# A change to a kernel

A Trainium2 kernel in raw Bass for eight cores. Each change is traced through the code before it is run; then its result is given, and at the end why.

## The inputs

From the reference program:

~~~python
D_MODEL = 1024
BATCH = 1
SEQ = 512
DEPTH = 1
N_META = 16
CHUNK = 64
PAD = CHUNK - N_META
M_HEADS = 4
R_HEADS = 4
HEAD_DIM = D_MODEL // (M_HEADS + R_HEADS)
M_WIDTH = M_HEADS * HEAD_DIM
R_WIDTH = R_HEADS * HEAD_DIM
MIX_WIDTH = M_WIDTH + R_WIDTH
PROJ_WIDTH = 4 * M_WIDTH + 4 * R_WIDTH + 2 * M_HEADS
PEER_HEADS = 8
PEER_KEYS = 128
PEER_EXPERTS = PEER_KEYS * PEER_KEYS
PEER_TOPK = 16
PEER_QDIM = 256
PEER_TOKEN_BLOCK = 256
ROPE_BASE = 10000.0
EPS = 1e-6
kernel_name = "hymba_mlstm_retnet_peer_block"
F32 = jnp.float32
_drawn_inputs = setup_inputs
def setup_inputs(seed: int = 0) -> dict:
    key = jax.random.key(seed)
    ks = jax.random.split(key, 16)
    nrm = jax.random.normal
    x = nrm(ks[0], (BATCH, SEQ, D_MODEL), F32)
    meta_tokens = nrm(ks[1], (N_META, D_MODEL), F32)
    norm1_w = 1.0 + 0.01 * nrm(ks[2], (DEPTH, D_MODEL), F32)
    w_in = nrm(ks[3], (DEPTH, D_MODEL, PROJ_WIDTH), F32) * D_MODEL ** -0.5
    i_bias = 0.1 * nrm(ks[4], (DEPTH, M_HEADS), F32)
    f_bias = jnp.linspace(3.0, 6.0, M_HEADS, dtype=F32)[None, :] + 0.01 * nrm(ks[5], (DEPTH, M_HEADS), F32)
    gate_bias = jnp.concatenate([i_bias, f_bias], axis=-1)
    m_norm_w = 1.0 + 0.01 * nrm(ks[6], (DEPTH, M_WIDTH), F32)
    r_norm_w = 1.0 + 0.01 * nrm(ks[7], (DEPTH, R_WIDTH), F32)
    w_out = nrm(ks[8], (DEPTH, MIX_WIDTH, D_MODEL), F32) * MIX_WIDTH ** -0.5
    norm2_w = 1.0 + 0.01 * nrm(ks[9], (DEPTH, D_MODEL), F32)
    peer_w_query = nrm(ks[10], (DEPTH, D_MODEL, PEER_HEADS * PEER_QDIM), F32) * D_MODEL ** -0.5
    peer_sub_keys = nrm(ks[11], (DEPTH, 2, PEER_KEYS, PEER_QDIM // 2), F32) * (PEER_QDIM // 2) ** -0.5
    peer_w_down = nrm(ks[12], (DEPTH, PEER_EXPERTS, D_MODEL), F32) * D_MODEL ** -0.5
    peer_w_up = nrm(ks[13], (DEPTH, PEER_EXPERTS, D_MODEL), F32) * PEER_HEADS ** -0.5
    final_norm_w = 1.0 + 0.01 * nrm(ks[14], (D_MODEL,), F32)
    return {"x": x, "meta_tokens": meta_tokens, "norm1_w": norm1_w, "w_in": w_in,
            "gate_bias": gate_bias, "m_norm_w": m_norm_w, "r_norm_w": r_norm_w, "w_out": w_out,
            "norm2_w": norm2_w, "peer_w_query": peer_w_query, "peer_sub_keys": peer_sub_keys,
            "peer_w_down": peer_w_down, "peer_w_up": peer_w_up, "final_norm_w": final_norm_w}
def setup_inputs(seed=0):
    import zlib
    import numpy as np
    out = dict(_drawn_inputs(seed))
    spreads = {}
    factors = {'m_norm_w': 23.843, 'r_norm_w': 41.726, 'norm2_w': 21.29, 'final_norm_w': 33.123}
    for name, (base, spread) in spreads.items():
        noise = np.random.default_rng([zlib.crc32(name.encode()), seed]).standard_normal(out[name].shape)
        drawn = base * np.exp(spread * noise) if base else spread * noise
        out[name] = __import__('jax').numpy.asarray(drawn.astype(out[name].dtype))
    for name, factor in factors.items():
        out[name] = (out[name] * factor).astype(out[name].dtype)
    return out
~~~

## The kernel

This version passes the check below. Parts that the changes do not touch are left out, as marked.

~~~python
import math
from contextlib import ExitStack
import concourse.bass as bass
from concourse import mybir
F32 = mybir.dt.float32
F32R = mybir.dt.float32r
F16 = mybir.dt.float16
BF16 = mybir.dt.bfloat16
U32 = mybir.dt.uint32
ALU = mybir.AluOpType
ACT = mybir.ActivationFunctionType
AX = mybir.AxisListType
CORES = 8
P = 128
D = 1024
KD = D // P
SEQ = 512
META = 16
PAD = 16
TOK = PAD + META + SEQ
NQ = SEQ // CORES
MH, RH = 4, 4
NH = MH + RH
HQ = MH * NQ
PH = 8
PAIRS = PH // 2
TOPK = 16
TOP8 = 8
NKEY = 128
EPS = 1e-6
# ... lines 31 to 33 left out
KT = len(ROWS)
# ... lines 35 to 41 left out
S_AT = [(7, 0), (4, 0), (4, HQ), (5, 0), (5, HQ)]
S_ORDER = [1, 2, 3, 4, 0]
KHALF = TOK // 2
NORM_OF = [KT - 1] + list(range(KT - 1))
F_ROW = 32
G_ROWS = 2 * F_ROW
G_FIRST = TOK // 2
RING = 6
# ... lines 50 to 56 stand in the diff
C_IOTA = C_MASK + 2 * NQ
# ... lines 58 to 72 stand in the diff
    with ctx:
        def sb(name, shape, dt=F32, scope=ctx):
            return scope.enter_context(nc.sbuf_tensor(name, shape, dt))
        def sem(name):
            return ctx.enter_context(nc.semaphore(name))
        def share_place(name, *groups):
            made, most = [], 0
            for group in groups:
                with ExitStack() as region:
                    made += [sb(n, shape, dt, region) for n, shape, dt in group]
                most = max(most, sum(math.prod(shape[1:]) * (2 if dt in (F16, BF16) else 4) for n, shape, dt in group))
            sb(name, [P, -(-most // 4)])
            return made
        raw = sb("raw", [P, RING, D])
        ident = sb("ident", [P, P])
        consts = sb("consts", [P, C_END])
        keys_t = sb("keys_t", [P, 2, NKEY])
        head_gain = sb("head_gain", [P, NH])
        sums = sb("sums", [P, 16])
# ... lines 92 to 100 stand in the diff
            with ExitStack() as region:
                xf = sb("xf", [P, KT, D], scope=region)
# ... lines 103 to 106 left out
            with ExitStack() as region:
                with ExitStack() as inner:
                    natural = sb("natural", [P, 2, MH, P], scope=inner)
# ... lines 110 to 116 left out
                pm_h = sb("pm_h", [P, KT, HQ], F32R, region)
                pm_l = sb("pm_l", [P, KT, HQ], F32R, region)
# ... lines 119 to 139 stand in the diff
        tv = sb("tv", [P, TOPK])
        ti = sb("ti", [P, TOPK], U32)
# ... lines 142 to 145 left out
        expd = sb("expd", [P, PAIRS, TOPK])
        den = sb("den", [P, PAIRS, 2])
# ... lines 148 to 159 stand in the diff
        qrot = sb("qrot", [P, HQ])
        tmp = sb("tmp", [P, 2, HQ])
# ... lines 162 to 164 left out
        hx = sb("hx", [P, 2, HQ])
        hsq = sb("hsq", [P, 2, HQ])
        ps = ctx.enter_context(nc.psum_tensor("ps", [P, 8, 512], F32))
        x_loaded = [sem(f"x_loaded{t}") for t in range(KT)]
        w_loaded = [sem(f"w_loaded{u}") for u in range(RING)]
# ... lines 170 to 177 stand in the diff
        wg_hi, wg_lo, g_mm, g_an, g_ln, g_u, g_fl, bc_done = (sem(n) for n in ("wg_hi", "wg_lo", "g_mm", "g_an", "g_ln", "g_u", "g_fl", "bc_done"))
        ones_ready, d_pre, d_exp, d_mask, floor_ready = (sem(n) for n in ("ones_ready", "d_pre", "d_exp", "d_mask", "floor_ready"))
        q_ready, qp_done, qp_hi, qp_lo, rot_ready = (sem(n) for n in ("q_ready", "qp_done", "qp_hi", "qp_lo", "rot_ready"))
        s_done, p_ready, p_hi, p_lo, sr_done, pr_ready, pr_hi, pr_lo = (sem(n) for n in ("s_done", "p_ready", "p_hi", "p_lo", "sr_done", "pr_ready", "pr_hi", "pr_lo"))
# ... lines 182 to 195 stand in the diff
        def norm_banks(n):
            b = 2 * (n % 2)
            return ps[:, b:b + 2, :].rearrange("p b (k c) -> p (b k) c", c=P)
        def own_twice(b):
            ks = slice(b * KD // 2, (b + 1) * KD // 2)
            return xq[:, ks, :, :], norm_banks(0)[:, ks, OWN0:OWN0 + NQ].unsqueeze(2).broadcast_to([P, KD // 2, 2, NQ])
        def tile_cols(t):
            return slice(T0[t], T0[t] + ROWS[t])
# ... lines 204 to 219 stand in the diff
            return ap[:, 2 * b:2 * b + 2, :].rearrange("p k n -> p (k n)")
        @block.sync
        def _(sp):
            def load_block(b):
                n = ring_use(b)
                if n >= RING:
# ... lines 226 to 232 stand in the diff
                sp.dma_start(raw[:, n % RING, :], w_blocks[b, :, :]).then_inc(w_loaded[n % RING], 16)
            def load_tokens(t):
                sp.dma_start(xf[0:ROWS[t], t, :], x_keys[tile_cols(t), :]).then_inc(x_loaded[t], 16)
# ... lines 236 to 261 left out
            sp.dma_start(fgain[:, :], final_gain).then_inc(res_loaded, 16)
            for b in range(B_OM + RING, B_VR + 2):
                load_block(b)
            sp.wait_ge(den_done, 1)
# ... lines 266 to 278 stand in the diff
        @block.gpsimd
        def _(pool):
# ... lines 281 to 300 left out
            last = prob[:, KT - 1, :]
            nc.gpsimd.affine_select(out=per_head(last), in_=per_head(last), compare_op=ALU.is_ge, fill=0.0, base=OWN0,
# ... lines 303 to 315 stand in the diff
                    pool.wait_ge(routed, 2 * i + k // TOP8 + 1)
                if n >= GRING:
                    pool.wait_ge(added, n - GRING + 1)
# ... lines 319 to 322 left out
        def _(act):
            own = [0]
            def link(ins):
                own[0] += 1
                ins.then_inc(act_step, 1)
                act.wait_ge(act_step, own[0])
# ... lines 329 to 342 left out
            def once(ap):
                return ap.rearrange("p (h q) -> p h q", q=2 * NQ)[:, :, 0:NQ]
# ... lines 345 to 406 left out
            def high_weights(*js):
                for j in js:
                    b = B_OM + j
# ... lines 410 to 427 stand in the diff
                high_weights(j + 1)
                copy_rows(g, 1)
# ... lines 430 to 457 left out
            rows_and_weights(2, 12)
            act.wait_ge(folded, 3)
# ... lines 460 to 520 stand in the diff
            def expert_diagonal(i, k):
# ... lines 522 to 526 left out
                if n >= DRING:
# ... lines 528 to 537 stand in the diff
                    if 1 <= i < PAIRS - 1 and k == 2:
# ... lines 539 to 545 stand in the diff
            act.wait_ge(f_dve, 1)
            nc.scalar.dma_start(out[:, 512:D], hg[NQ:P, 0:512]).then_inc(stored, 16)
        @block.vector
        def _(dve):
            own = [0]
# ... lines 551 to 555 left out
            def link(ins):
                step(ins)
                behind()
# ... lines 559 to 646 left out
            def weigh_scores(weights, ready):
                for t in S_ORDER:
                    bank, at = S_AT[t]
                    r = ROWS[t]
                    ins = nc.vector.scalar_tensor_tensor(prob[0:r, t, :], ps[0:r, bank, at:at + HQ], SCALE, weights[0:r, t, :], ALU.mult, ALU.mult)
# ... lines 652 to 658 left out
            def low_pa(g, b):
                dve.wait_ge(pa_hi, 4 * g + b + 1)
                low, bank = bank_tiles(b, 1)
                high, _ = bank_tiles(b, 0)
                nc.vector.tensor_tensor(low, bank, high.bitcast(F32), ALU.subtract).then_inc(pa_lo, 1)
            def low_weights(j):
                dve.wait_ge(w_hi, j + 1)
                nc.vector.tensor_tensor(split_place(j)[:, 1, :], raw[:, (B_OM + j) % RING, :], split_place(j)[:, 0, :].bitcast(F32),
# ... lines 667 to 673 stand in the diff
                dve.wait_ge(mean_done, g + 1)
                nc.vector.tensor_tensor(hx[:, g, :], hx[:, g, :], ps[:, 4 + g, 0:HQ], ALU.subtract).then_inc(xc_ready, 1)
                dve.wait_ge(xc_ready, g + 1)
                scale = gains(0) if g == 0 else per_head(og[:, 1, :])
                step(nc.vector.tensor_tensor(per_head(tmp[:, g, :]), per_head(hx[:, g, :]), scale, ALU.mult))
# ... lines 679 to 691 stand in the diff
            weigh_scores(prob, p_ready)
# ... lines 693 to 731 left out
            dve.wait_ge(o_ready, 2)
# ... lines 733 to 760 stand in the diff
                par = i % 2
                first, second = slice(0, TOP8), slice(TOP8, TOPK)
# ... lines 763 to 801 left out
            def dot(i, k):
                n = gather_at(i, k)
                dve.wait_ge(gathered[n % GRING], 16 * (n // GRING + 1))
                nc.vector.scalar_tensor_tensor(rows[:, n % GRING, 0, :], rows[:, n % GRING, 0, :], 1.0, hg[:, :], ALU.mult, ALU.mult,
                                               accum_out=dots[:, i, k:k + 1]).then_inc(dotted, 1)
            def gate_mask(i):
# ... lines 808 to 810 left out
                if i >= 2:
                    dve.wait_ge(diag_ready, (i - 1) * TOPK)
# ... lines 813 to 828 stand in the diff
                    if i < PAIRS - 1 and k == (2 if i == 0 else 5):
# ... lines 830 to 835 left out
        def _(pe):
            def three(out_ap, stat, mov, first=True, last=True):
                for i, (s_, m_) in enumerate(((stat[0], mov[0]), (stat[0], mov[1]), (stat[1], mov[0]))):
                    ins = nc.tensor.matmul(out_ap, s_, m_, start=first and i == 0, stop=last and i == 2)
# ... lines 840 to 845 stand in the diff
                pe.wait_ge(w_loaded[n % RING], 16 * (n // RING + 1))
                return raw[:, n % RING, :]
# ... lines 848 to 984 left out
            def mean(g):
                pe.wait_ge(x_ready, g + 1)
                nc.tensor.matmul(ps[:, 4 + g, 0:HQ], consts[:, C_MEAN:C_MEAN + P], hx[:, g, :], start=True, stop=True).then_inc(mean_done, 1)
            def variance(g):
                pe.wait_ge(sq_ready, g + 1)
                nc.tensor.matmul(ps[:, 4 + g, HQ:2 * HQ], consts[:, C_MEAN:C_MEAN + P], hsq[:, g, :], start=True, stop=True).then_inc(var_done, 1)
# ... lines 991 to 1015 left out
                fold(1, 4, 0)
# ... lines 1017 to 1119 stand in the diff
            nc.tensor.matmul(ps[:, 7, 0:1], consts[:, C_MASK:C_MASK + 2 * NQ], sums[:, KT + 2:KT + 3], start=True, stop=True).then_inc(y_summed, 1)
def shape_constants(np):
    f32 = np.float32
    consts = np.zeros((P, C_END), f32)
    half = P // 2
# ... lines 1125 to 1129 left out
    ret = np.zeros((P, KT, RH, NQ), f32)
# ... lines 1131 to 1135 left out
    gate_consts, rope = [], []
# ... lines 1137 to 1148 left out
        rope.append(np.stack([np.cos(ang), sin], axis=1).astype(f32))
    return consts, ret.reshape(P, KT, HQ), gate_consts, rope
def kernel(x, meta_tokens, norm1_w, w_in, gate_bias, m_norm_w, r_norm_w, w_out, norm2_w,
# ... lines 1152 to 1155 left out
    def columns(w):
        w = np.asarray(w)
        n = w.shape[1] // P
        return w.reshape(KD, P, n, P).transpose(2, 1, 0, 3).reshape(n, P, D)
    def gate_rows(g):
        rows = np.zeros(g.shape[:-1] + (G_ROWS,), g.dtype)
        rows[..., :MH] = g[..., :MH]
        rows[..., F_ROW:F_ROW + MH] = g[..., MH:]
        return rows
    w_in0 = np.asarray(w_in)[0]
# ... lines 1166 to 1173 stand in the diff
        "w_gates": gate_rows(w_in0[:, 4 * (MH + RH) * P:]).reshape(KD, P, G_ROWS).transpose(1, 0, 2),
# ... lines 1175 to 1181 stand in the diff
        "consts": consts,
        "ret": ret,
# ... lines 1184 to 1188 left out
    for c in range(CORES):
        front = np.zeros((PAD + NQ * (CORES - 1 - c), D), x0.dtype)
# ... lines 1191 to 1197 stand in the diff
    out = nc.dram_tensor("out_dram", (NQ, D), F32, kind="ExternalOutput").ap()
    mixer_peer_kernel(nc, *(args["in_" + n] for n in (
# ... lines 1200 to 1203 left out
~~~

## The check

Each version is built for the chip and then run in the instruction-level simulator with its race detector on. The run must end, and the outputs must be finite and agree with the reference within bounds. A version can fail by a data race, a semaphore race, a deadlock, NaN or inf, wrong values, a read of memory that it has not written, or a refusal by the build. The simulator fills memory that was never written with NaN and refuses most reads of bytes that still belong to an earlier tile. The race detector takes semaphore waits and drains, with what follows from them, as order. Queue order serves between TensorE's matmuls and transposes, except in the row-tile case below; on another engine it does not order a compute instruction's write after an earlier compute instruction's read, whatever the distance. It also counts as data races, when nothing orders them, two engines on one PSUM bank and 32-partition quadrant, reads included; two matmuls from different row tiles of one tiling mode into one bank and quadrant; and two Pool instructions in which different Q7 cores both read or both write the same 16 partitions, the cores being counted from each operand's start partition. A wait on an engine's compute instruction covers its earlier compute instructions. Most reads of SBUF or PSUM bytes last written under another tensor's name are refused, padding included.

## Change 1, to the kernel above

~~~diff
--- before.py
+++ after.py
@@ -50,7 +50,6 @@
 B_QM, B_QR, B_KM, B_KR, B_OM, B_VM, B_OR, B_VR, B_WO = range(0, 36, 4)
 B_PQ = B_WO + NH
 B_END = B_PQ + 4 * PAIRS
-MIXED = 4
 SPLITS = 4
 C_MEAN, C_ONE = 0, P
 C_MASK = 2 * P
@@ -58,15 +57,16 @@
 C_END = C_IOTA + TOPK
 GRING = 9
 DRING = 4
+LATE = range(B_PQ - 2, B_PQ)
 FIRST = range(B_PQ, B_PQ + 4)
 FINAL = range(FIRST.stop + RING, B_END)
-FIRST_SLOT = 10
+FIRST_SLOT = 14
 def gather_at(i, k):
     return i * TOPK + k
 def blocks_used(b):
-    return b + 1 if b < B_KR else b + 1 - (FIRST.stop - B_KR)
+    return b + 1 if b < B_KR else b + 1 - (B_WO - B_KR)
 def ring_use(b):
-    return b if b < B_PQ else None if b in FIRST or b in FINAL else b - len(FIRST)
+    return b if b < LATE.start else None if b in LATE or b in FIRST or b in FINAL else b - len(LATE) - len(FIRST)
 def mixer_peer_kernel(nc, x_keys, x_own_in, w_blocks, w_gates, gate_bias, head_gains, gain1_in, gain2_in, final_gain,
                       keys_in, ident_in, consts_in, gate_consts, rope_in, ret_in, w_experts, out):
     ctx = ExitStack()
@@ -92,9 +92,9 @@
         rstd = sb("rstd", [P, 8])
         xt_h, xt_l, w_split, pq_final = share_place("xt_place", [("xt_h", [P, KD, TOK], F32R), ("xt_l", [P, KD, TOK], F32R)],
                                                     [("w_split", [P, SPLITS, 2, D], F32R)], [("pq_final", [P, len(FINAL), D], F32)])
-        wk_h, wk_l, gain2, h_res, hg, fgain = share_place(
+        wk_h, wk_l, gain2, h_res, h_gained, fgain, hg = share_place(
             "wk_place", [("wk_h", [P, 2, D], F32R), ("wk_l", [P, 2, D], F32R)],
-            [("gain2", [P, D], F32), ("h_res", [P, D], F32), ("hg", [P, D], F32), ("fgain", [P, D // 2], F32)])
+            [(n, [P, D // 2], F32) for n in ("gain2", "h_res", "h_gained", "fgain")] + [("hg", [P, D], F32)])
         with ExitStack() as mixer_rows:
             xn_h = sb("xn_h", [P, KT, D], F32R, mixer_rows)
             xn_l = sb("xn_l", [P, KT, D], F32R, mixer_rows)
@@ -119,21 +119,18 @@
         with ExitStack() as region:
             rows = sb("rows", [P, GRING, 2, D], scope=region)
         with ExitStack() as region:
-            wo_split = sb("wo_split", [P, MH, 2, D], F32R, region)
+            wo_late = sb("wo_late", [P, len(LATE), D], scope=region)
         with ExitStack() as region:
-            sb("before_split", [P, FIRST_SLOT, D], scope=region)
-            pq_split = sb("pq_split", [P, 2, len(FIRST), D], F32R, region)
-        with ExitStack() as region:
-            sb("before_first", [P, FIRST_SLOT + len(FIRST), D], scope=region)
+            sb("before_first", [P, FIRST_SLOT, D], scope=region)
             pq_first = sb("pq_first", [P, len(FIRST), D], scope=region)
         sb("row_place", [P, 2 * KT * D + max(4 * TOK + 5 * KT * HQ, (KT + 2) * D + 3 * KD * G_ROWS)])
-        (qp_h, qp_l, paT, gmask, diag, junk2, qx, sc, sc_rest, cand, cand_rest, eq, pick, query_rows) = share_place(
+        (qp_h, qp_l, paT, gmask, diag, junk2, query_rows, qx, sc, sc_rest, cand, cand_rest, eq, pick) = share_place(
             "qp_place", [("qp_h", [P, KD, HQ], F32R), ("qp_l", [P, KD, HQ], F32R)],
             [("paT", [P, KD, MH, 2, NQ], F32R)],
-            [("gmask", [P, 2, TOPK, NQ], F32), ("diag", [P, DRING, NQ], F32), ("junk2", [P, D], BF16), ("qx", [P, 2, 2 * P], F32), ("sc", [P, 2, 2, NKEY], F32),
+            [("gmask", [P, 2, TOPK, NQ], F32), ("diag", [P, DRING, NQ], F32), ("junk2", [P, D // 2], BF16),
+             ("query_rows", [P, 2, 2 * P], F32), ("qx", [P, 2, 2 * P], F32), ("sc", [P, 2, 2, NKEY], F32),
              ("sc_rest", [P, 2, NKEY], F32), ("cand", [P, TOPK, TOPK], F32), ("cand_rest", [P, TOPK * TOPK], F32),
-             ("eq", [P, 2, 2 * TOP8, TOPK], F16), ("pick", [P, 2, 2 * TOP8, TOPK], F16)],
-            [("query_rows", [P, 2, 2, P], F32)])
+             ("eq", [P, 2, 2 * TOP8, TOPK], F16), ("pick", [P, 2, 2 * TOP8, TOPK], F16)])
         topv = sb("topv", [P, 2, TOPK])
         topi = sb("topi", [P, 2, TOPK], U32)
         topf = sb("topf", [P, 2, TOPK], F16)
@@ -148,12 +145,12 @@
         dots = sb("dots", [P, PAIRS, TOPK])
         acts = sb("acts", [P, PAIRS, TOPK])
         gates = sb("gates", [P, PAIRS, TOPK])
-        ret, y_l = share_place("ret_place", [("ret", [P, KT, HQ], F32)], [("y_l", [P, NH, 2, NQ], F32R)])
-        rope, xt2 = share_place("rope_place", [("rope", [P, 2, TOK], F32)], [("xt2", [P, KD, P], F32)])
-        xq, xo, xp = share_place("xq_place", [("xq", [P, KD, 2, NQ], F32)], [("xo", [P, KD, 2, NQ], F32R)], [("xp", [P, KD, 2, NQ], F32R)])
+        ret = sb("ret", [P, KT, HQ])
+        rope, xt2 = share_place("rope_place", [("rope", [P, 2, TOK], F32)], [("xt2", [P, KD // 2, 2, NQ], F32)])
+        xq, xo = share_place("xq_place", [("xq", [P, KD, 2, NQ], F32)], [("xo", [P, KD, 2, NQ], F32R)])
         ones_r = sb("ones_r", [P, P], F32R)
         gb = sb("gb", [G_ROWS, 1])
-        gconst, y_h = share_place("gconst_place", [("gconst", [MH, TOK + MH * P], F32)], [("y_h", [P, NH, 2, NQ], F32R)])
+        gconst, y = share_place("gconst_place", [("gconst", [MH, TOK + MH * P], F32)], [("y", [P, NH, NQ], F32)])
         own_rows = sb("own_rows", [MH, 2, NQ])
         u_col = sb("u_col", [P, KT, MH])
         qT = sb("qT", [P, 2, HQ])
@@ -170,8 +167,8 @@
         gathered = [sem(f"gathered{s}") for s in range(GRING)]
         first_loaded, wg_loaded, const_loaded, table_loaded = (sem(n) for n in ("first_loaded", "wg_loaded", "const_loaded", "table_loaded"))
         res_loaded, stored = sem("res_loaded"), sem("stored")
-        pq_loaded, xo_ready, w_hi, w_lo_pool, w_lo_dve, w_spent, nat_hi, nat_ready, folded, yh_ready = (
-            sem(n) for n in ("pq_loaded", "xo_ready", "w_hi", "w_lo_pool", "w_lo_dve", "w_spent", "nat_hi", "nat_ready", "folded", "yh_ready"))
+        pq_loaded, late_loaded, xo_ready, w_hi, w_lo_pool, w_lo_dve, w_spent, nat_hi, nat_ready, folded = (
+            sem(n) for n in ("pq_loaded", "late_loaded", "xo_ready", "w_hi", "w_lo_pool", "w_lo_dve", "w_spent", "nat_hi", "nat_ready", "folded"))
         w_used, k_hi, k_lo, k_done, k_turned = (sem(n) for n in ("w_used", "k_hi", "k_lo", "k_done", "k_turned"))
         act_step, dve_step = sem("act_step"), sem("dve_step")
         nt_r, nt_xn, nt_tr, nt_hi, nt_lo, own_xn, own_tr, xq_act, xq_dve, xn_hi, xn_split = (sem(n) for n in ("nt_r", "nt_xn", "nt_tr", "nt_hi", "nt_lo", "own_xn", "own_tr", "xq_act", "xq_dve", "xn_hi", "xn_split"))
@@ -182,14 +179,14 @@
         den_done, den_read, pa_done, pa_hi, pa_lo = (sem(n) for n in ("den_done", "den_read", "pa_done", "pa_hi", "pa_lo"))
         o_ready, x_ready, mean_done, xc_ready, sq_ready, var_done, hr_ready, y_ready = (
             sem(n) for n in ("o_ready", "x_ready", "mean_done", "xc_ready", "sq_ready", "var_done", "hr_ready", "y_ready"))
-        op_done, hg_ready, h_ready, n2_tr, xt2_ready = (sem(n) for n in ("op_done", "hg_ready", "h_ready", "n2_tr", "xt2_ready"))
+        hg_ready, h_ready, n2_tr, xt2_ready = (sem(n) for n in ("hg_ready", "h_ready", "n2_tr", "xt2_ready"))
         final_loaded, y_done = sem("final_loaded"), sem("y_done")
-        pq_hi, pq_lo_pool, pq_lo_dve, xp_hi, xp_ready, q_turned = (sem(n) for n in ("pq_hi", "pq_lo_pool", "pq_lo_dve", "xp_hi", "xp_ready", "q_turned"))
+        q_left, q_right, q_turned, doubled, hg_doubled = (sem(n) for n in ("q_left", "q_right", "q_turned", "doubled", "hg_doubled"))
         sc_cut, top_known, qx_ready, sc_done, sc_ready, sc_used = (sem(n) for n in ("sc_cut", "top_known", "qx_ready", "sc_done", "sc_ready", "sc_used"))
         dist_ready, exp_ready, routed, dotted, gated, diag_ready, added = (
             sem(n) for n in ("dist_ready", "exp_ready", "routed", "dotted", "gated", "diag_ready", "added"))
-        h_squared, y_squared, y_summed, f_r, f_dve = (
-            sem(n) for n in ("h_squared", "y_squared", "y_summed", "f_r", "f_dve"))
+        h_squared, h_summed, y_squared, y_summed, f_r, f_dve = (
+            sem(n) for n in ("h_squared", "h_summed", "y_squared", "y_summed", "f_r", "f_dve"))
         block = ctx.enter_context(nc.Block())
         def per_head(ap):
             return ap.rearrange("p (h q) -> p h q", q=NQ)
@@ -204,16 +201,18 @@
         def bank_tiles(b, part):
             return paT[:, 2 * b:2 * b + 2, :, part, :], ps[:, b, :].rearrange("p (k h q) -> p k h q", k=2, q=NQ)
         def split_place(j):
-            first = B_WO - B_OM
-            return wo_split[:, j - first, :, :] if first <= j < first + MH else w_split[:, j % SPLITS, :, :]
-        def row_parts(g, pair, part):
-            return ps[:, (4 if g == MIXED else 6) + pair, :].rearrange("p (h a c) -> p h a c", h=2, a=2)[:, :, part, :]
+            return w_split[:, j % SPLITS, :, :]
+        def row_parts(pair, part):
+            return ps[:, 6 + pair, :].rearrange("p (h a c) -> p h a c", h=2, a=2)[:, :, part, :]
         def row_place(g, pair):
-            return query_rows[:, pair, :, :] if g == MIXED else natural[:, g % 2, 2 * pair:2 * pair + 2, :]
-        def low_first(n):
-            return pq_split[:, 1, n, :], pq_first[:, n, :], pq_split[:, 0, n, :].bitcast(F32)
-        def transposed(half):
-            return ps[:, 2 + half, :].rearrange("p (k c q) -> p k c q", c=2, q=NQ)
+            return natural[:, g % 2, 2 * pair:2 * pair + 2, :]
+        def token_half(n):
+            return xt2[:, 2 * n:2 * n + 2, :, :].rearrange("p j a q -> p (j a q)"), ps[:, 1, 2 * n * P:2 * (n + 1) * P]
+        def turned_query(i, half):
+            at = (2 + i % 2) * P
+            return ps[:, 2 + half, at:at + P]
+        def column_tile(bank, half):
+            return ps[half * NQ:(half + 1) * NQ, bank, :]
         def lo_ready(j):
             return (w_lo_dve if j % 2 else w_lo_pool), j // 2 + 1
         def two_tiles(ap, b):
@@ -226,7 +225,7 @@
                     before = n - RING
                     if B_KR <= before < B_OM:
                         sp.wait_ge(k_lo, before - B_KR + 1)
-                    elif before >= B_OM:
+                    elif B_OM <= before < B_WO:
                         sp.wait_ge(*lo_ready(before - B_OM))
                     else:
                         sp.wait_ge(w_used, blocks_used(before))
@@ -266,13 +265,16 @@
             sp.wait_ge(pr_lo, 2)
             for n, b in enumerate(FIRST):
                 sp.dma_start(pq_first[:, n, :], w_blocks[b, :, :]).then_inc(pq_loaded, 16)
-            for b in range(B_VR + 2, B_PQ):
+            for b in range(B_VR + 2, LATE.start):
                 load_block(b)
+            sp.wait_ge(pa_done, 2 * (KD // 2))
+            for n, b in enumerate(LATE):
+                sp.dma_start(wo_late[:, n, :], w_blocks[b, :, :]).then_inc(late_loaded, 16)
+            sp.wait_ge(w_spent, B_WO - B_OM)
+            for n, b in enumerate(FINAL):
+                sp.dma_start(pq_final[:, n, :], w_blocks[b, :, :]).then_inc(final_loaded, 16)
             for b in range(FIRST.stop, FINAL.start):
                 load_block(b)
-            sp.wait_ge(op_done, 2)
-            for n, b in enumerate(FINAL):
-                sp.dma_start(pq_final[:, n, :], w_blocks[b, :, :]).then_inc(final_loaded, 16)
             sp.wait_ge(f_dve, 1)
             sp.dma_start(out[:, 0:512], hg[0:NQ, 0:512]).then_inc(stored, 16)
             sp.wait_ge(stored, 32)
@@ -303,13 +305,10 @@
                                     pattern=[[0, MH], [1, NQ]], channel_multiplier=-1).then_inc(d_mask, 1)
             split_low(2)
             split_low(3)
-            for j in range(0, B_PQ - B_OM, 2):
+            for j in range(0, B_WO - B_OM, 2):
                 pool.wait_ge(w_hi, j + 1)
                 nc.gpsimd.tensor_tensor(split_place(j)[:, 1, :], raw[:, (B_OM + j) % RING, :], split_place(j)[:, 0, :].bitcast(F32),
                                         ALU.subtract).then_inc(w_lo_pool, 1)
-            for n in range(len(FIRST) // 2, len(FIRST)):
-                pool.wait_ge(pq_hi, n + 1)
-                nc.gpsimd.tensor_tensor(*low_first(n), ALU.subtract).then_inc(pq_lo_pool, 1)
             for n in range(PAIRS * TOPK):
                 i, k = divmod(n, TOPK)
                 if k % TOP8 == 0:
@@ -410,18 +409,14 @@
                     act.wait_ge(w_loaded[b % RING], 16 * (b // RING + 1))
                     if j < SPLITS:
                         act.wait_ge(k_done, RH)
-                    elif b < B_WO:
+                    else:
                         act.wait_ge(w_spent, j - SPLITS + 1)
-                    elif b < B_WO + MH:
-                        act.wait_ge(pa_done, 2 * (KD // 2))
-                    else:
-                        act.wait_ge(w_spent, j - MH - SPLITS + 1)
                     nc.scalar.copy(split_place(j)[:, 0, :], raw[:, b % RING, :]).then_inc(w_hi, 1)
             def copy_rows(g, pair):
                 act.wait_ge(w_spent, MH * g + 2 * pair + 2)
-                if 2 <= g < MIXED:
+                if g >= 2:
                     act.wait_ge(folded, g - 1)
-                nc.scalar.copy(row_place(g, pair), row_parts(g, pair, 0)).then_inc(nat_hi, 1)
+                nc.scalar.copy(row_place(g, pair), row_parts(pair, 0)).then_inc(nat_hi, 1)
             def rows_and_weights(g, j):
                 high_weights(j)
                 copy_rows(g, 0)
@@ -460,61 +455,35 @@
             nc.scalar.activation(og[:, 1, :], ps[:, 5, HQ:2 * HQ], ACT.Exp, scale=-1.0)
             nc.scalar.copy(tmp[:, 1, :], ps[:, 5, HQ:2 * HQ]).then_inc(o_ready, 1)
             high_pa(1, 3)
-            high_weights(16, 17)
             copy_rows(3, 0)
-            high_weights(18)
             copy_rows(3, 1)
-            high_weights(19, 20)
             head_square(1)
-            high_weights(21)
             head_rstd(1)
-            high_weights(22, 23)
-            for n in range(len(FIRST)):
-                act.wait_ge(pq_loaded, 16 * len(FIRST))
-                act.wait_ge(x_ready, 2)
-                nc.scalar.copy(pq_split[:, 0, n, :], pq_first[:, n, :]).then_inc(pq_hi, 1)
-            def row_rstd(n, part, src, ready, squared):
-                at = KT + 2 * n
+            def read_query(i):
+                act.wait_ge(w_used, blocks_used(B_PQ + 4 * i + 3))
+                nc.scalar.copy(query_rows[:, i % 2, P:2 * P], ps[:, 4 + i % 2, P:2 * P]).then_inc(q_right, 1)
+                if i >= 1:
+                    nc.scalar.copy(query_rows[:, i % 2, 0:P], ps[:, 4 + i % 2, 0:P]).then_inc(q_left, 1)
                 for half in range(2):
-                    act.wait_ge(*ready(half))
-                    nc.scalar.activation(junk2[part, half * 512:(half + 1) * 512], src(half), ACT.Square,
-                                         accum_out=sums[part, at + half:at + half + 1]).then_inc(squared, 1)
-                    act.wait_ge(squared, half + 1)
-                    if half == 0:
-                        link(nc.scalar.activation(sums[part, at:at + 1], sums[part, at:at + 1], ACT.Identity, bias=EPS, scale=1.0 / D))
-                link(nc.scalar.activation(sums[part, at:at + 1], sums[part, at + 1:at + 2], ACT.Ln, bias=sums[part, at:at + 1], scale=1.0 / D))
-                return nc.scalar.activation(rstd[part, KT + n:KT + n + 1], sums[part, at:at + 1], ACT.Exp, scale=-0.5)
+                    act.wait_ge(q_turned, 2 * i + half + 1)
+                    nc.scalar.copy(qx[:, i % 2, half * P:(half + 1) * P], turned_query(i, half)).then_inc(qx_ready, 1)
+                for half in range(2):
+                    act.wait_ge(sc_done, 2 * i + half + 1)
+                    if i >= 2:
+                        act.wait_ge(sc_used, 2 * (i - 2) + half + 1)
+                    nc.scalar.copy(sc[:, i % 2, half, :], ps[:, 2 + half, (i % 2) * NKEY:(i % 2 + 1) * NKEY]).then_inc(sc_ready, 1)
+            act.wait_ge(n2_tr, 1)
+            nc.scalar.copy(*token_half(0)).then_inc(xt2_ready, 1)
+            nc.scalar.copy(h_res[:, :], ps[:, 0, :]).then_inc(h_ready, 1)
+            nc.scalar.activation(junk2[:, :], ps[:, 0, :], ACT.Square, accum_out=sums[:, KT:KT + 1]).then_inc(h_squared, 1)
+            read_query(0)
+            act.wait_ge(h_summed, 1)
+            link(nc.scalar.activation(sums[:, KT + 1:KT + 2], ps[:, 7, 1:2], ACT.Ln, bias=EPS, scale=1.0 / D))
+            link(nc.scalar.activation(rstd[:, KT:KT + 1], sums[:, KT + 1:KT + 2], ACT.Exp, scale=-0.5))
+            norm2 = rstd[:, KT:KT + 1]
             for half in range(2):
-                act.wait_ge(n2_tr, half + 1)
-                nc.scalar.copy(xp[:, 4 * half:4 * half + 4, 0, :], transposed(half)[:, :, 0, :]).then_inc(xp_hi, 1)
-            for half in range(2):
-                act.wait_ge(xp_ready, half + 1)
-                nc.scalar.copy(xt2[:, 4 * half:4 * half + 4, :].rearrange("p k n -> p (k n)"), ps[:, 2 + half, :]).then_inc(xt2_ready, 1)
-            def read_scores(i, half):
-                par = i % 2
-                act.wait_ge(sc_done, 2 * i + half + 1)
-                if i >= 2:
-                    act.wait_ge(sc_used, 2 * (i - 2) + half + 1)
-                nc.scalar.copy(sc[:, par, half, :], ps[:, 2 + half, par * NKEY:(par + 1) * NKEY]).then_inc(sc_ready, 1)
-            for half in range(2):
-                copy_rows(MIXED, half)
-            for half in range(2):
-                act.wait_ge(q_turned, half + 1)
-                nc.scalar.copy(qx[:, 0, half * P:(half + 1) * P], ps[:, 2 + half, 2 * P:3 * P]).then_inc(qx_ready, 1)
-                read_scores(0, half)
-            for half in range(2):
-                act.wait_ge(hg_ready, half + 1)
-                nc.scalar.copy(h_res[:, half * 512:(half + 1) * 512], ps[:, half, :]).then_inc(h_ready, 1)
-            link(row_rstd(0, slice(0, P), lambda half: h_res[:, half * 512:(half + 1) * 512], lambda half: (h_ready, half + 1), h_squared))
-            norm2 = rstd[:, KT:KT + 1]
-            def query(i):
-                par = i % 2
-                for half in range(2):
-                    act.wait_ge(w_used, blocks_used(B_PQ + 4 * i + 2 * half + 1))
-                    if i >= 2:
-                        act.wait_ge(sc_done, 2 * (i - 2) + half + 1)
-                    nc.scalar.copy(per_head(qx[:, par, half * P:(half + 1) * P]), once(ps[:, 4 + half, par * 2 * P:(par + 1) * 2 * P])).then_inc(qx_ready, 1)
-                    read_scores(i, half)
+                act.wait_ge(doubled, half + 1)
+                nc.scalar.copy(hg[:, half * 512:(half + 1) * 512], ps[:, 1 - half, :]).then_inc(hg_doubled, 1)
             def exp_gates(i):
                 act.wait_ge(dist_ready, i + 1)
                 nc.scalar.activation(expd[:, i, :], dist[:, i, :], ACT.Exp, scale=norm2, accum_out=den[:, i, 0:1]).then_inc(exp_ready, 1)
@@ -528,10 +497,10 @@
                     act.wait_ge(added, n - DRING + 1)
                 nc.scalar.mul(diag[:, n % DRING, :], gmask[:, i % 2, k, :], acts[:, i, k:k + 1]).then_inc(diag_ready, 1)
             exp_gates(0)
-            query(1)
-            query(2)
+            read_query(1)
+            read_query(2)
             exp_gates(1)
-            query(3)
+            read_query(3)
             for i in range(PAIRS):
                 for k in range(TOPK):
                     expert_diagonal(i, k)
@@ -539,7 +508,7 @@
                         exp_gates(i + 1)
             nc.scalar.preload_act_table_set("natural_log_exp_and_others")
             act.wait_ge(y_done, 1)
-            nc.scalar.activation(junk2[:, 0:512], ps[:, 6, :], ACT.Square, accum_out=sums[:, KT + 2:KT + 3]).then_inc(y_squared, 1)
+            nc.scalar.activation(junk2[:, :], ps[:, 6, :], ACT.Square, accum_out=sums[:, KT + 2:KT + 3]).then_inc(y_squared, 1)
             act.wait_ge(y_summed, 1)
             link(nc.scalar.activation(sums[:, KT + 3:KT + 4], ps[:, 7, 0:1], ACT.Ln, bias=EPS, scale=1.0 / D))
             nc.scalar.activation(rstd[:, KT + 1:KT + 2], sums[:, KT + 3:KT + 4], ACT.Exp, scale=-0.5).then_inc(f_r, 1)
@@ -667,7 +636,7 @@
                                         ALU.subtract).then_inc(w_lo_dve, 1)
             def weight_parts(g, pair):
                 dve.wait_ge(nat_hi, 2 * g + pair + 1)
-                nc.vector.tensor_tensor(row_place(g, pair), row_place(g, pair), row_parts(g, pair, 1), ALU.add).then_inc(nat_ready, 1)
+                nc.vector.tensor_tensor(row_place(g, pair), row_place(g, pair), row_parts(pair, 1), ALU.add).then_inc(nat_ready, 1)
             def gains(g):
                 return head_gain[:, g * MH:(g + 1) * MH].unsqueeze(2).broadcast_to([P, MH, NQ])
             def center(g):
@@ -679,13 +648,7 @@
             def head_outputs(g):
                 dve.wait_ge(hr_ready, g + 1)
                 behind()
-                twice, heads = [P, MH, 2, NQ], slice(g * MH, (g + 1) * MH)
-                nc.vector.tensor_tensor(y_h[:, heads, :, :], per_head(tmp[:, g, :]).unsqueeze(2).broadcast_to(twice),
-                                        per_head(hsq[:, g, :]).unsqueeze(2).broadcast_to(twice), ALU.mult).then_inc(yh_ready, 1)
-                dve.wait_ge(yh_ready, g + 1)
-                link(nc.vector.tensor_tensor(hx[:, g, :], tmp[:, g, :], hsq[:, g, :], ALU.mult))
-                nc.vector.tensor_tensor(y_l[:, heads, :, :], per_head(hx[:, g, :]).unsqueeze(2).broadcast_to(twice),
-                                        y_h[:, heads, :, :].bitcast(F32), ALU.subtract).then_inc(y_ready, 1)
+                nc.vector.tensor_tensor(y[:, g * MH:(g + 1) * MH, :], per_head(tmp[:, g, :]), per_head(hsq[:, g, :]), ALU.mult).then_inc(y_ready, 1)
             dve.wait_ge(s_done, KT)
             dve.wait_ge(d_exp, 2)
             dve.wait_ge(d_mask, 1)
@@ -733,28 +696,25 @@
             link(nc.vector.tensor_scalar(og[:, 1, :], og[:, 1, :], 1.0, None, ALU.add))
             step(nc.vector.reciprocal(og[:, 1, :], og[:, 1, :]))
             weight_parts(3, 0)
-            low_weights(17)
             weight_parts(3, 1)
             behind()
             link(nc.vector.tensor_tensor(og[:, 1, :], og[:, 1, :], tmp[:, 1, :], ALU.mult))
             step(nc.vector.tensor_tensor(per_head(og[:, 1, :]), per_head(og[:, 1, :]), gains(1), ALU.mult))
-            low_weights(19)
             dve.wait_ge(folded, 4)
             nc.vector.tensor_copy(hx[:, 1, :], ps[:, 5, 0:HQ]).then_inc(x_ready, 1)
             dve.wait_ge(x_ready, 2)
             behind()
             center(1)
-            low_weights(21)
             head_outputs(1)
-            low_weights(23)
-            for n in range(len(FIRST) // 2):
-                dve.wait_ge(pq_hi, n + 1)
-                nc.vector.tensor_tensor(*low_first(n), ALU.subtract).then_inc(pq_lo_dve, 1)
             dve.wait_ge(res_loaded, 48)
+            dve.wait_ge(w_used, blocks_used(B_PQ - 1))
             for half in range(2):
-                cols = slice(half * 512, (half + 1) * 512)
-                dve.wait_ge(op_done, half + 1)
-                nc.vector.tensor_tensor(hg[:, cols], ps[:, half, :], gain2[:, cols], ALU.mult).then_inc(hg_ready, 1)
+                cols = slice(half * 2 * P, (half + 1) * 2 * P)
+                nc.vector.tensor_tensor(h_gained[:, cols], ps[:, 0, cols], gain2[:, cols], ALU.mult).then_inc(hg_ready, 1)
+            dve.wait_ge(n2_tr, 2)
+            nc.vector.tensor_copy(*token_half(1)).then_inc(xt2_ready, 1)
+            dve.wait_ge(w_used, blocks_used(B_PQ + 3))
+            nc.vector.tensor_copy(query_rows[:, 0, 0:P], ps[:, 4, 0:P]).then_inc(q_left, 1)
             iota = consts[:, C_IOTA:C_IOTA + TOPK]
             square = [P, TOPK, TOPK]
             def route(i):
@@ -813,16 +773,10 @@
                 full = [P, TOPK, NQ]
                 nc.vector.tensor_tensor(gmask[:, i % 2, :, :], consts[:, C_MASK:C_MASK + NQ].unsqueeze(1).broadcast_to(full),
                                         gates[:, i, :].unsqueeze(2).broadcast_to(full), ALU.mult).then_inc(gated, 1)
-            for half in range(2):
-                dve.wait_ge(xp_hi, half + 1)
-                ks = slice(4 * half, 4 * half + 4)
-                nc.vector.tensor_tensor(xp[:, ks, 1, :], transposed(half)[:, :, 1, :], xp[:, ks, 0, :].bitcast(F32), ALU.subtract).then_inc(xp_ready, 1)
-            for half in range(2):
-                weight_parts(MIXED, half)
-            dve.wait_ge(hg_ready, 2)
             route(0)
             route(1)
             gate_mask(0)
+            dve.wait_ge(hg_doubled, 2)
             for i in range(PAIRS):
                 for k in range(TOPK):
                     dot(i, k)
@@ -840,6 +794,12 @@
                 return ins
             def block_of(b):
                 n = ring_use(b)
+                if b in LATE:
+                    pe.wait_ge(late_loaded, 16 * len(LATE))
+                    return wo_late[:, b - LATE.start, :]
+                if b in FIRST:
+                    pe.wait_ge(pq_loaded, 16 * len(FIRST))
+                    return pq_first[:, b - FIRST.start, :]
                 if b in FINAL:
                     pe.wait_ge(final_loaded, 16 * len(FINAL))
                     return pq_final[:, b - FINAL.start, :]
@@ -1017,103 +977,77 @@
             pe.wait_ge(pr_lo, 2)
             weighted_tokens(pr_h, pr_l, after={0: mlstm_fold, 1: lambda: mean(0), 4: lambda: variance(0), 5: retention_gates, 6: retention_fold})
             pe.wait_ge(res_loaded, 48)
-            pe.wait_ge(pa_lo, 6)
-            def residual(half):
-                nc.tensor.matmul(ps[:, half, :], ident[:, :], h_res[:, half * 512:(half + 1) * 512], start=True, stop=False)
+            pe.wait_ge(pa_lo, 5)
+            def residual(bank):
+                for half in range(2):
+                    nc.tensor.matmul(column_tile(bank, half), ident[:, half * NQ:(half + 1) * NQ], h_res[:, :], start=True, stop=False)
             residual(0)
             pe.wait_ge(nat_ready, 6)
             head_values(3)
-            residual(1)
             pe.wait_ge(o_ready, 2)
             fold(3, 5, 0)
-            def out_rows(h, y, part, half, last=False):
-                return nc.tensor.matmul(ps[:, half, :], y[:, h, :, :].rearrange("p c q -> p (c q)"),
-                                        split_place(B_WO - B_OM + h)[:, part, half * 512:(half + 1) * 512], start=False, stop=last)
+            def out_rows(h):
+                w = block_of(B_WO + h)
+                for half in range(2):
+                    ins = nc.tensor.matmul(column_tile(0, half), y[:, h, :], w[:, half * 512:(half + 1) * 512], start=False, stop=h == NH - 1)
+                ins.then_inc(w_used, 1)
+                return ins
             pe.wait_ge(y_ready, 1)
-            for h in range(MH):
-                pe.wait_ge(*lo_ready(B_WO - B_OM + h))
-                for y, part in ((y_h, 0), (y_h, 1), (y_l, 0)):
-                    for half in range(2):
-                        out_rows(h, y, part, half)
-                if h == 0:
-                    mean(1)
-                if h == 1:
-                    variance(1)
-            pe.wait_ge(yh_ready, 2)
-            for half in range(2):
-                for h in range(MH, NH):
-                    pe.wait_ge(w_hi, B_WO - B_OM + h + 1)
-                    out_rows(h, y_h, 0, half)
+            out_rows(0)
+            mean(1)
+            out_rows(1)
+            out_rows(2)
+            variance(1)
+            out_rows(3)
             pe.wait_ge(y_ready, 2)
-            for half in range(2):
-                for h in range(MH, NH):
-                    out_rows(h, y_l, 0, half)
-            for half in range(2):
-                for h in range(MH, NH):
-                    pe.wait_ge(*lo_ready(B_WO - B_OM + h))
-                    ins = out_rows(h, y_h, 1, half, h == NH - 1)
-                ins.then_inc(op_done, 1)
+            for h in range(MH, NH):
+                out_rows(h)
             for half in range(2):
                 pe.wait_ge(hg_ready, half + 1)
-                for k in range(4 * half, 4 * half + 4):
-                    ins = nc.tensor.transpose(ps[:, 2 + half, (k % 4) * P:(k % 4 + 1) * P], hg[:, k * P:(k + 1) * P], ident[:, :])
+                for j in range(2 * half, 2 * half + 2):
+                    ins = nc.tensor.transpose(ps[:, 1, j * P:(j + 1) * P], h_gained[:, j * P:(j + 1) * P], ident[:, :])
                 ins.then_inc(n2_tr, 1)
-            def expert_query(i, half, second):
-                w = block_of(B_PQ + 4 * i + 2 * half + second)
-                at = (i % 2) * 2 * P + second * P
-                for k in range(KD):
-                    ins = nc.tensor.matmul(ps[:, 4 + half, at:at + P], w[:, k * P:(k + 1) * P], xt2[:, k, :], start=k == 0, stop=k == KD - 1)
-                ins.then_inc(w_used, 1)
-            def key_scores(i, half):
-                pe.wait_ge(qx_ready, 2 * i + half + 1)
-                if i >= 1:
-                    pe.wait_ge(sc_ready, 2 * i + half - 1)
-                at = (i % 2) * NKEY
-                nc.tensor.matmul(ps[:, 2 + half, at:at + NKEY], qx[:, i % 2, half * P:(half + 1) * P], keys_t[:, half, :],
-                                 start=True, stop=True).then_inc(sc_done, 1)
-            def first_query(n, half):
-                pe.wait_ge(*((pq_lo_dve, n + 1) if n < len(FIRST) // 2 else (pq_lo_pool, n + 1 - len(FIRST) // 2)))
-                pe.wait_ge(xp_ready, half + 1)
-                for k in range(half * KD // 2, (half + 1) * KD // 2):
-                    ins = nc.tensor.matmul(ps[:, 4 + n // 2, (n % 2) * 2 * P:(n % 2 + 1) * 2 * P].rearrange("p (a c) -> p a c", a=2),
-                                           xp[:, k, :, :].rearrange("p a q -> p (a q)"), pq_split[:, :, n, k * P:(k + 1) * P],
-                                           start=k == 0, stop=k == KD - 1)
-                if half == 1:
-                    ins.then_inc(w_spent, 1)
-            def turn_queries(half):
-                pe.wait_ge(nat_ready, 2 * MIXED + half + 1)
-                pe.wait_ge(xt2_ready, half + 1)
-                for second in range(2):
-                    at = 2 * P + second * NQ
-                    ins = nc.tensor.matmul(ps[:, 2 + half, at:at + NQ], query_rows[:, half, second, :], consts[:, C_MASK:C_MASK + NQ],
-                                           start=True, stop=True)
-                ins.then_inc(q_turned, 1)
-            for n, half in ((0, 0), (2, 0), (0, 1), (1, 0), (1, 1), (2, 1), (3, 0), (3, 1)):
-                first_query(n, half)
+            def expert_query(i):
+                for part in range(2):
+                    if i == 0:
+                        pe.wait_ge(xt2_ready, part + 1)
+                    w = [block_of(B_PQ + 4 * i + 2 * part + second) for second in range(2)]
+                    for k in range(KD // 2):
+                        for second in range(2):
+                            ins = nc.tensor.matmul(column_tile(4 + i % 2, second)[:, 0:2 * P], xt2[:, 2 * part + k // 2, k % 2, :],
+                                                   w[second][:, 2 * k * P:2 * (k + 1) * P], start=part == k == 0, stop=part == 1 and k == KD // 2 - 1)
+                    ins.then_inc(w_used, 2)
+            def turn_queries(i):
+                for half, ready in ((1, q_right), (0, q_left)):
+                    pe.wait_ge(ready, i + 1)
+                for half in range(2):
+                    nc.tensor.transpose(turned_query(i, half), query_rows[:, i % 2, half * P:(half + 1) * P], ident[:, :]).then_inc(q_turned, 1)
+            def key_scores(i):
+                for half in range(2):
+                    pe.wait_ge(qx_ready, 2 * i + half + 1)
+                    nc.tensor.matmul(ps[:, 2 + half, (i % 2) * NKEY:(i % 2 + 1) * NKEY], qx[:, i % 2, half * P:(half + 1) * P], keys_t[:, half, :],
+                                     start=True, stop=True).then_inc(sc_done, 1)
+            expert_query(0)
             turn_queries(0)
-            key_scores(0, 0)
-            turn_queries(1)
-            key_scores(0, 1)
-            pe.wait_ge(xt2_ready, 2)
-            pe.wait_ge(nat_ready, 2 * MIXED + 2)
+            key_scores(0)
+            pe.wait_ge(h_squared, 1)
+            nc.tensor.matmul(ps[:, 7, 1:2], consts[:, C_MASK:C_MASK + 2 * NQ], sums[:, KT:KT + 1], start=True, stop=True).then_inc(h_summed, 1)
+            for half in range(2):
+                part = slice(half * NQ, (half + 1) * NQ)
+                nc.tensor.matmul(ps[:, 1 - half, :], consts[part, C_MASK:C_MASK + 2 * NQ], h_gained[part, :], start=True, stop=True).then_inc(doubled, 1)
             for i in range(1, PAIRS):
-                pe.wait_ge(qx_ready, 2 * i - 1)
-                expert_query(i, 0, 0)
-                expert_query(i, 0, 1)
-                expert_query(i, 1, 0)
-                key_scores(i, 0)
-                expert_query(i, 1, 1)
-                key_scores(i, 1)
-            pe.wait_ge(h_ready, 2)
-            def column_tile(half):
-                return ps[half * NQ:(half + 1) * NQ, 6, :]
-            for half in range(2):
-                nc.tensor.matmul(column_tile(half), ident[:, 0:NQ], h_res[:, half * 512:(half + 1) * 512], start=True, stop=False)
+                if i >= 2:
+                    pe.wait_ge(sc_ready, 2 * (i - 1))
+                expert_query(i)
+                turn_queries(i)
+                key_scores(i)
+            pe.wait_ge(h_ready, 1)
+            residual(6)
             for n in range(PAIRS * TOPK):
                 last = n == PAIRS * TOPK - 1
                 pe.wait_ge(diag_ready, n + 1)
                 for half in range(2):
-                    ins = nc.tensor.matmul(column_tile(half), diag[:, n % DRING, :], rows[:, n % GRING, 1, half * 512:(half + 1) * 512],
+                    ins = nc.tensor.matmul(column_tile(6, half), diag[:, n % DRING, :], rows[:, n % GRING, 1, half * 512:(half + 1) * 512],
                                            start=False, stop=last)
                 ins.then_inc(y_done if last else added, 1)
             pe.wait_ge(y_squared, 1)
@@ -1166,8 +1100,8 @@
     part = [w_in0[:, n * MH * P:(n + 1) * MH * P] for n in range(8)]
     mq, mk, mv, mo, rq, rk, rv, rg = (columns(w) for w in part)
     mk_turned = np.asarray(part[1]).T.reshape(MH, P, D)
-    pq = columns(np.asarray(peer_w_query)[0])
-    pq = np.stack([pq[2 * (i + second * PAIRS) + s] for i in range(PAIRS) for s in range(2) for second in range(2)])
+    pq = np.asarray(peer_w_query)[0].reshape(2, 2, 2, P, 2, PAIRS, 2 * P)
+    pq = pq.transpose(5, 1, 4, 3, 2, 0, 6).reshape(4 * PAIRS, P, D)
     consts, ret, gate_consts, rope = shape_constants(np)
     shared = {
         "w_blocks": np.concatenate([mq, rq, mk_turned, rk, mo, mv, rg, rv, np.asarray(w_out)[0].reshape(NH, P, D), pq], axis=0),
@@ -1175,7 +1109,7 @@
         "gate_bias": gate_rows(np.asarray(gate_bias)).reshape(G_ROWS, 1),
         "head_gains": np.concatenate([np.asarray(m_norm_w).reshape(MH, P), np.asarray(r_norm_w).reshape(RH, P)], axis=0).T,
         "gain1": np.broadcast_to(np.asarray(norm1_w).reshape(1, D), (P, D)),
-        "gain2": np.broadcast_to(np.asarray(norm2_w).reshape(1, D), (P, D)),
+        "gain2": np.repeat(np.asarray(norm2_w).reshape(2, D // 2), NQ, axis=0),
         "final_gain": np.repeat(np.asarray(final_norm_w).reshape(2, D // 2), NQ, axis=0),
         "keys": np.asarray(peer_sub_keys)[0].transpose(2, 0, 1),
         "ident": np.eye(P, dtype=np.float32),
@@ -1191,7 +1125,7 @@
         own = x0[NQ * c:NQ * (c + 1)]
         in_maps.append({**shared,
                         "in_x_keys": np.ascontiguousarray(np.concatenate([front, meta, x0[:NQ * (c + 1)]], axis=0)),
-                        "in_x_own": np.ascontiguousarray(np.concatenate([own, own], axis=0)),
+                        "in_x_own": np.concatenate([own[:, :D // 2], own[:, D // 2:]], axis=0),
                         "in_gate_consts": gate_consts[c], "in_rope": rope[c]})
     nc = bacc.Bacc("TRN2", target_bir_lowering=False, num_devices=1)
     args = {n: nc.dram_tensor(n, a.shape, F32, kind="ExternalInput").ap() for n, a in in_maps[0].items()}
~~~

### Trace

1. Hunks, in order.
 - Constants: `LATE` = 38..39, `FIRST_SLOT` 14, `blocks_used` and `ring_use` changed.
 - SBUF: half-width `gain2`, `h_res`, `h_gained`, `fgain` plus full `hg`; `wo_late` replaces `wo_split`; `pq_split` is gone; `query_rows` moves; `xt2` becomes [P,4,2,64]; `y` replaces `y_h` and `y_l`.
 - Semaphores: `late_loaded`, `q_left`, `q_right`, `doubled`, `hg_doubled`, `h_summed` added.
 - Helpers: `token_half` on bank 1, `turned_query` on banks 2 and 3, `column_tile`.
 - SP: late blocks, FINAL moved forward.
 - Pool: the last split loop removed, the one before it shortened.
 - ACT: `read_query`, norm and doubling.
 - DVE: single-output head product, `h_gained`, second token half, left query half.
 - PE: `out_rows` in fp32 on column tiles of bank 0, transposes into bank 1, queries on banks 4 and 5.
 - Host: `pq` layout, `gain2`, `x_own`.

2. Ring. B_WO = 32, B_PQ = 40, FIRST = 40..43, FINAL = 50..55. `ring_use(44)` = 44-2-4 = 38 and `ring_use(49)` = 43. The load of block 30 has before = 24 and waits `lo_ready(8)`. Block 37 has before = 31 and waits `lo_ready(15)`, `w_lo_dve` >= 8. Block 44 has before = 32 and waits `w_used` >= 32+1-20 = 13, which is the first increment of `out_rows` after the 12 of blocks 0..11. Slot 2 holds n = 32, and PE waits 16*6 = 96 there. These agree.

3. Counts on `w_used`. After eight `out_rows` it is 20 = `blocks_used(39)`. `expert_query(0)` adds 2 twice, giving 24 = `blocks_used(43)`. For i = 3, 36 = `blocks_used(55)`. All meet their waits.

4. Places. `pq_first` started at slot 10+4 = 14 and still does; its DMA keeps `pr_lo` >= 2. `wo_late` lies on the first 8 KiB of `xn_h`. Can its DMA overtake PE reads of the normalized rows? `sp.wait_ge(pa_done, 2 * (KD // 2))` stands before it, the gate that the old ACT write had. `pq_final` lies on `w_split`; `sp.wait_ge(w_spent, B_WO - B_OM)` is 16, past the last split block. Gathers overwrite both `wo_late` and `pq_first`, but they wait on `routed`, which depends on scores that follow `expert_query(0)`. That orders them.

5. Query layout. `reshape(2, 2, 2, P, 2, PAIRS, 2 * P)` reads feature = a*512 + part*256 + jj*128 + c. After the transpose the block is 4i+2part+second, and its columns are jj*512 + a*256 + col. PE uses slice 2kP with `xt2[:, 2*part + k//2, k%2, :]`, so jj = k//2 and a = k%2. Transposing `h_gained` puts a*64+q in each tile's free dimension, which matches. The first trip (part 0, k 0) has start, the last (part 1, k 3) has stop. Each column tile covers its own two quadrants, so one start does not clear the other's bits.

6. Residual. `ident[:, 64:128]` with `h_res` yields rows 64..127, the right column half, in ps[64:128]. `in_x_own` is stacked to match. Eight heads accumulate onto it with start=False. The values are right.

7. Bank 0 readers. DVE, after `w_used` >= 20, reads `ps[:, 0, 0:256]` (`hg_ready` 1), then `ps[:, 0, 256:512]` (`hg_ready` 2). PE needs only `hg_ready` >= 1 for transposes j = 0, 1, which give `n2_tr` 1. ACT waits `act.wait_ge(n2_tr, 1)`, copies the first token half, then runs `nc.scalar.copy(h_res[:, :], ps[:, 0, :])`. Does anything place DVE's second read before ACT's read? `n2_tr` 1 implies `hg_ready` 1 only, and ACT never waits for 2 here. All quadrants of bank 0 are read by two engines with no order, which the check counts as a race.

8. Bank 1, same window. After j = 1 PE waits `hg_ready` >= 2 and transposes j = 2 into `ps[:, 1, 256:384]`. ACT, released by `n2_tr` 1, reads `ps[:, 1, 0:256]` with `nc.scalar.copy(*token_half(0))`. The columns differ, but bank and quadrants are the same. The Trainium skill's PSUM page states that PE write against ACT read collides in one bank × quadrant even at disjoint columns. PE has no wait on `xt2_ready` before j = 2 and ACT none on `n2_tr` 2. This is open on every schedule.

9. Bank 1 again: DVE's `token_half(1)` waits `n2_tr` >= 2 and ACT's `token_half(0)` waits >= 1; neither waits for the other. Two readers of one bank, unordered.

10. Bank 4. ACT waits `w_used` >= 24 and reads `ps[:, 4, P:2 * P]`; DVE waits the same value and reads `ps[:, 4, 0:P]`. Does a prior wait separate them? `q_right` and `q_left` are awaited by PE only. This is another unordered pair. For i >= 1 ACT reads both halves itself, so those trips are clean.

11. `xt2_ready`. ACT increments it for half 0 and DVE for half 1. PE's `pe.wait_ge(xt2_ready, part + 1)` with part 0 can be met by DVE's increment while half 0 is unwritten. That is a semaphore race too, reached later than steps 7 and 8.

12. Later accesses. The doubling matmuls write bank 1, then bank 0; `h_squared` 1 covers ACT's earlier reads and `xt2_ready` 2 both token copies. Partitions 0..63 and 64..127 go to different banks, so the row tiles do not clash. Bank 4 is rewritten at i = 2 after both `q_left` and `q_right`. No wait cycle appears: SP reaches FINAL after `w_spent` 16, which PE gives without blocks 44 onward.

13. Weighing: counts, places and layouts hold. The first faults met are the shared-bank accesses around the second norm, bank 1 (PE write against ACT read) and bank 0 (DVE against ACT reads). No line orders them on any schedule. The ambiguous `xt2_ready` wait comes afterwards. The forecast is a data race by PSUM bank conflict.

Verdict before the run: it fails with a data race (chance of passing: 4 in 100).

### Result

The version failed with a data race.

~~~text
PsumBankConflict: PSUM bank conflict (core 0): Activation READ(ps) and the earlier PE WRITE(ps) both use PSUM bank 1, partitions 0-31, and nothing orders them: the earlier instruction is PE instruction #900 and engine Activation is only synchronized with PE instructions through #898.
Prior Instruction I-2685 :  PE Matmult out=[dt.float32@ps_set+896:[[4096, 128], [1, 128]]] in=[dt.float32@ident_set:[[128, 128], [1, 128]], dt.float32@h_gained_set+384:[[512, 128], [1, 128]]] start_tensor_calc=True stop_tensor_calc=True is_transpose=True tile_size=(128, 128) tile_position=(0, 0)  update:S[n2_tr]++1
Current Instruction I-681 : ACT TensorCopy wait:S[n2_tr]>=1 out=[dt.float32@xt2_set:[[512, 128], [1, 256]]] in=[dt.float32@ps_set+512:[[4096, 128], [1, 256]]]  update:S[xt2_ready]++1
~~~

## Trying a fix

Step 8 found this: `n2_tr` 1 admits Activation's bank 1 read while PE instruction #900 writes there. ACT needs `n2_tr` 2, which also settles step 7. DVE waits for ACT's `xt2_ready` 1 (steps 9, 11) and `q_right` 1 (step 10).

~~~diff
--- before.py
+++ after.py
@@ -473,5 +473,5 @@
                         act.wait_ge(sc_used, 2 * (i - 2) + half + 1)
                     nc.scalar.copy(sc[:, i % 2, half, :], ps[:, 2 + half, (i % 2) * NKEY:(i % 2 + 1) * NKEY]).then_inc(sc_ready, 1)
-            act.wait_ge(n2_tr, 1)
+            act.wait_ge(n2_tr, 2)
             nc.scalar.copy(*token_half(0)).then_inc(xt2_ready, 1)
             nc.scalar.copy(h_res[:, :], ps[:, 0, :]).then_inc(h_ready, 1)
@@ -713,6 +713,8 @@
                 nc.vector.tensor_tensor(h_gained[:, cols], ps[:, 0, cols], gain2[:, cols], ALU.mult).then_inc(hg_ready, 1)
             dve.wait_ge(n2_tr, 2)
+            dve.wait_ge(xt2_ready, 1)
             nc.vector.tensor_copy(*token_half(1)).then_inc(xt2_ready, 1)
             dve.wait_ge(w_used, blocks_used(B_PQ + 3))
+            dve.wait_ge(q_right, 1)
             nc.vector.tensor_copy(query_rows[:, 0, 0:P], ps[:, 4, 0:P]).then_inc(q_left, 1)
             iota = consts[:, C_IOTA:C_IOTA + TOPK]
~~~

`n2_tr` 2 follows all four transposes and both DVE reads of bank 0. The DVE increment of `xt2_ready` becomes the second in every order, and bank 4 is read by ACT, then DVE. No cycle is added: ACT's first increments need neither DVE copy. The main risk is a second fault in left-out lines or in later accesses to the reused places; the printed waits cover those. Chance of passing: 83 in 100.

The patched version passed the check.

The pass shows that with one wait raised and two added the check finds no unordered access; it tested no wait alone, and the patched version was not run on a chip. One sentence before the run was too wide: ACT's first increment of `q_right` does need DVE's token copy, because `expert_query(0)` waits for `xt2_ready` 2 before its last matmuls. That copy stands before DVE's wait for `q_right`, so there is still no cycle. This cures the fault. ACT's first token copy can no longer overlap the second pair of transposes, and ACT and DVE take turns on banks 1 and 4. Another place to mend is the placement: a bank for each half, as the old `transposed(half)` had. That alone would remove the faults of steps 8 and 9, but not those of steps 7, 10 and 11.

## Why change 1 failed

The deciding rule goes by PSUM bank and 32-partition quadrant, not by column. It stands in the check's description and on the Trainium skill's PSUM page. Before the change, `transposed(half)` put each half in its own bank, 2 or 3, so a wait for `n2_tr` of `half + 1` was enough.

A chip could be harmed too: when the two accesses overlap in time, the page gives a `PSUM_COLLISION` error, and the reader mostly gets wrong data. How often they would overlap here was not measured.

The trace in hindsight. Step 8 decided it, with the same ACT read. It named the j = 2 transpose where the message shows j = 3; both stand after the first increment of `n2_tr`.

The failing run stopped at this pair, so it does not show the faults of steps 7, 9, 10 and 11, though the code supports each. The patched version has none of them:
- One raised wait covers both DVE reads of bank 0.
- DVE takes its token half after ACT's.
- DVE reads its part of bank 4 after ACT's.
- ACT's increment of `xt2_ready` is always the first. DVE's comes after it, so it cannot meet PE's first wait early.

The pass also agrees with the counts and layouts of steps 2 to 6, which the patch leaves as they were.

To carry over. When a change packs two halves of a PSUM result into one bank and the same quadrants and releases the reader after the first half, check that the producer's writes of the second half are ordered against that read, because disjoint columns do not separate them. Two engines that only read the same bank and quadrant need an order too.
